# A change to a kernel

A Trainium2 kernel in Tile for eight cores. Each change is traced through the code before it is run; then its result is given, and at the end why.

## The inputs

From the reference program:

~~~python
D_MODEL = 1024
BATCH = 1
SEQ = 2048
DEPTH = 1
CHUNK = 64
ATTN_HEADS = 16
ATTN_KV_HEADS = 2
HEAD_DIM = 64
WINDOW = 128
WINDOW_CHUNKS = WINDOW // CHUNK
ROPE_THETA = 500000.0
ROT_DIM = HEAD_DIM // 4
SSD_EXPAND = 2
SSD_INNER = SSD_EXPAND * D_MODEL
SSD_HEAD_DIM = 64
SSD_HEADS = SSD_INNER // SSD_HEAD_DIM
SSD_GROUPS = 4
SSD_STATE = 128
CONV_WIDTH = 4
N_BRANCHES = 2
ATTN_Q = ATTN_HEADS * HEAD_DIM
ATTN_KV = ATTN_KV_HEADS * HEAD_DIM
SSD_BC = SSD_GROUPS * SSD_STATE
CONV_DIM = SSD_INNER + 2 * SSD_BC
IN_WIDTHS = (ATTN_Q, ATTN_KV, ATTN_KV, ATTN_Q, SSD_INNER, CONV_DIM, SSD_HEADS, N_BRANCHES * D_MODEL)
IN_DIM = sum(IN_WIDTHS)
DEEPNORM_ALPHA = (2.0 * DEPTH) ** 0.25
DEEPNORM_BETA = (8.0 * DEPTH) ** -0.25
LN_EPS = 1e-5
RMS_EPS = 1e-5
DT_MIN = 1e-3
DT_MAX = 1e-1
kernel_name = 'hybrid_swa_sink_ssd_gated_merge_layer'
_drawn_inputs = setup_float32
def setup_float32(seed: int = 0) -> dict:
    key = jax.random.key(0)
    ks = jax.random.split(key, 20)
    f32 = jnp.float32
    nrm = lambda k, shape, s: jax.random.normal(k, shape, f32) * s
    u = jax.random.uniform(ks[10], (DEPTH, SSD_HEADS), f32)
    dt0 = jnp.exp(u * (math.log(DT_MAX) - math.log(DT_MIN)) + math.log(DT_MIN))
    dt_bias = dt0 + jnp.log(-jnp.expm1(-dt0))
    a_log = jnp.log(jax.random.uniform(ks[11], (DEPTH, SSD_HEADS), f32, 1.0, 16.0))
    return {
        'x': nrm(ks[0], (BATCH, SEQ, D_MODEL), 1.0),
        'c': nrm(ks[1], (BATCH, D_MODEL), 1.0),
        'w_ada': nrm(ks[2], (DEPTH, D_MODEL, 3 * D_MODEL), D_MODEL ** -0.5),
        'b_ada': nrm(ks[3], (DEPTH, 3 * D_MODEL), 0.02),
        'w_in': nrm(ks[4], (DEPTH, D_MODEL, IN_DIM), D_MODEL ** -0.5),
        'b_qkv': nrm(ks[5], (DEPTH, ATTN_Q + 2 * ATTN_KV), 0.02),
        'b_merge': nrm(ks[6], (DEPTH, N_BRANCHES * D_MODEL), 0.02),
        'attn_sinks': nrm(ks[7], (DEPTH, ATTN_HEADS), 1.0),
        'conv_w': nrm(ks[8], (DEPTH, CONV_WIDTH, CONV_DIM), CONV_WIDTH ** -0.5),
        'conv_b': nrm(ks[9], (DEPTH, CONV_DIM), 0.02),
        'dt_bias': dt_bias,
        'a_log': a_log,
        'd_skip': 1.0 + nrm(ks[12], (DEPTH, SSD_HEADS), 0.1),
        'ssd_norm_w': 1.0 + nrm(ks[13], (DEPTH, SSD_INNER), 0.1),
        'w_branch_attn': nrm(ks[14], (DEPTH, ATTN_Q, D_MODEL), ATTN_Q ** -0.5 * DEEPNORM_BETA),
        'w_branch_ssd': nrm(ks[15], (DEPTH, SSD_INNER, D_MODEL), SSD_INNER ** -0.5 * DEEPNORM_BETA),
        'w_out': nrm(ks[16], (DEPTH, D_MODEL, D_MODEL), D_MODEL ** -0.5 * DEEPNORM_BETA),
        'ln_g': 1.0 + nrm(ks[17], (DEPTH, D_MODEL), 0.1),
        'ln_b': nrm(ks[18], (DEPTH, D_MODEL), 0.02),
    }
def setup_float32(seed=0):
    import zlib
    import numpy as np
    out = dict(_drawn_inputs(seed))
    spreads = {}
    factors = {'b_ada': 8.0,
     'b_qkv': 37.167,
     'b_merge': 8.0,
     'attn_sinks': 34.538,
     'conv_b': 8.0,
     'd_skip': 8.0,
     'ssd_norm_w': 5.277,
     'ln_b': 2.925}
    for name, (base, spread) in spreads.items():
        noise = np.random.default_rng([zlib.crc32(name.encode()), seed]).standard_normal(out[name].shape)
        drawn = base * np.exp(spread * noise) if base else spread * noise
        out[name] = __import__('jax').numpy.asarray(drawn.astype(out[name].dtype))
    for name, factor in factors.items():
        out[name] = (out[name] * factor).astype(out[name].dtype)
    return out
def setup_inputs():
    return {k: jnp.asarray(v).astype(jnp.bfloat16) for k, v in setup_float32(0).items()}
~~~

## The kernel

This version passes the check below. Parts that the changes do not touch are left out, as marked.

~~~python
import math
import numpy as np
import concourse.bass as bass
from concourse.replica_groups import get_cc_xor_peer_info
from concourse import mybir
BF = mybir.dt.bfloat16
F32 = mybir.dt.float32
ACTF = mybir.ActivationFunctionType
ALU = mybir.AluOpType
AX = mybir.AxisListType
D = 1024
C_Q, C_K, C_V, C_GA, C_Z, C_X, C_DT, C_MG = 0, 1024, 1152, 1280, 2304, 4352, 7424, 7456
ALPHA = 2.0 ** 0.25
LN_EPS = 1e-5
RMS_EPS = 1e-5
ALL = [list(range(8))]
def input_shard_spec():
    ax = ("core_a", "core_b", "hbm")
    return {"w_ada": (None, None, ax), "b_ada": (None, ax)}
def _consts():
    import ml_dtypes
    i = np.arange(128)
    ident = (i[:, None] == i[None, :]).astype(np.float32)
    triu = (i[:, None] <= i[None, :]).astype(np.float32)
    low = (i[:, None] > i[None, :]).astype(np.float32)
    cm = np.concatenate([ident, triu, low], axis=1).astype(ml_dtypes.bfloat16)
    inv = 500000.0 ** (-np.arange(8, dtype=np.float32) / 8)
    pos = (np.arange(2048 + 128) - 128).astype(np.float32)
    ang = pos[:, None] * inv[None, :]
    c, s = np.cos(ang), np.sin(ang)
    rope = np.concatenate([c, c, s, s], axis=1).astype(np.float32)
# ... lines 32 to 34 left out
    flags[0, :, 1] = -1e30
    return cm, rope, flags.reshape(8 * 128, 2)
def kernel(tc, ins, outs):
    nc = tc.nc
    out = outs[0]
    V, S, G, T = nc.vector, nc.scalar, nc.gpsimd, nc.tensor
    x, w_in = ins["x"], ins["w_in"]
    cm_np, rope_np, flags_np = _consts()
    cm_d = nc.inline_tensor(cm_np, name="cmasks")
    rope_d = nc.inline_tensor(rope_np, name="ropetab")
    flags_d = nc.inline_tensor(flags_np, name="flagtab")
    pid = nc.partition_id()
    from contextlib import ExitStack
    with ExitStack() as es:
        cp = es.enter_context(tc.tile_pool(name="const", bufs=1))
        wp = es.enter_context(tc.tile_pool(name="wstream", bufs=4))
        rp = es.enter_context(tc.tile_pool(name="rot", bufs=2))
        pg = es.enter_context(tc.tile_pool(name="psg", bufs=4, space=bass.MemoryType.PSUM))
        pw = es.enter_context(tc.tile_pool(name="psw", bufs=2, space=bass.MemoryType.PSUM))
        def pst(shape, dt=F32, name="g"):
            return pg.tile(shape, dt, name=name, tag="g")
        def psw(shape, dt=F32, name="w"):
            return pw.tile(shape, dt, name=name, tag="w")
        A = nc.scalar.dma_start
        Y = nc.sync.dma_start
        c_sb = cp.tile([128, 8], BF, name="c_sb")
        bada = cp.tile([1, 384], BF, name="bada")
        wada = cp.tile([128, 8, 384], BF, name="wada", tag="s_wada")
        cm = cp.tile([128, 384], BF, name="cm")
        xr = cp.tile([128, 3, D], BF, name="xr")
        rows1 = cp.tile([120, 128], BF, name="rows1")
        rows2 = cp.tile([32, 128], BF, name="rows2")
        bqkv = cp.tile([128, 1280], BF, name="bqkv")
        hp = cp.tile([128, 2, 32], BF, name="hp")
        flg = cp.tile([128, 2], F32, name="flg")
        cs = cp.tile([128, 4, 2, 16], F32, name="cs")
        wdt = cp.tile([128, 8, 32], BF, name="wdt")
        Y(out=c_sb[:], in_=ins["c"][0, :].rearrange("(p k) -> p k", k=8))
        Y(out=bada[:], in_=ins["b_ada"][:, :])
        for h in range(2):
            Y(out=wada[:, 4 * h:4 * h + 4, :], in_=ins["w_ada"][0].rearrange("(p k) n -> p k n", k=8)[:, 4 * h:4 * h + 4, :])
        A(out=xr[:, 1, :], in_=x[0, bass.ds(pid * 256, 128), :])
        A(out=xr[:, 2, :], in_=x[0, bass.ds(pid * 256 + 128, 128), :])
        A(out=xr[64:128, 0, :], in_=x[0, bass.ds(((pid * 2 + 15) % 16) * 128 + 64, 64), :])
        A(out=cm[:], in_=cm_d[:, :])
        nhalf = cp.tile([128, 8], F32, name="nhalf")
        G.memset(nhalf[:], -0.5)
        G.dma_start(out=rows1[0:96, :], in_=ins["conv_w"][0].rearrange("k (f c) -> (k f) c", c=128))
        G.dma_start(out=rows1[96:120, :], in_=ins["conv_b"][0].rearrange("(f c) -> f c", c=128))
        warm = cp.tile([128, 1], F32, name="warm")
        G.memset(warm[:], 1.0)
        G.tensor_tensor(warm[:], warm[:], nhalf[:, 0:1], op=ALU.pow)
        for i, nm in enumerate(["dt_bias", "a_log"]):
            G.dma_start(out=hp[:, i, :], in_=ins[nm][0:1, :].broadcast_to([128, 32]))
        A(out=wdt[:], in_=w_in[0, :, C_DT:C_DT + 32].rearrange("(k p) n -> p k n", p=128))
        G.dma_start(out=flg[:], in_=flags_d[bass.ds(pid * 128, 128), :])
        Y(out=rows2[0:16, :], in_=ins["b_merge"][0].rearrange("(f c) -> f c", c=128))
        Y(out=rows2[16:32, :], in_=ins["ssd_norm_w"][0].rearrange("(f c) -> f c", c=128))
        ident, triu, low = cm[:, 0:128], cm[:, 128:256], cm[:, 256:384]
        def wtile(src, n=512, after=None):
            w = wp.tile([128, 8, 512], BF, name="wchunk", tag="w")
            d = nc.sync.dma_start(out=w[:, :, 0:n], in_=src.rearrange("(k p) n -> p k n", p=128))
            if after is not None:
                tc.add_manual_dep(
                    d.ins, after.ins.name,
                    mybir.DependencyInfo(mybir.DependencyClass.Sync, mybir.DependencyReason.DATA),
                    reason="weights queue behind the ada exchange")
            return w
        def wload(c0, n=512, after=None):
            return wtile(w_in[0, :, c0:c0 + n], n, after)
        ones = cp.tile([128, 128], BF, name="ones")
        V.memset(ones[:], 1.0)
        hot = cp.tile([128, 512], BF, name="hot")
        V.memset(hot[:], 0.0)
        ps_hot = pst([128, 512], name="ps_hot")
        def warm_pe(n, src):
            for _ in range(n):
                T.matmul(ps_hot[:], ones[:], src, start=True, stop=True)
        warm_pe(8, hot[:])
        two = cp.tile([1, 1], BF, name="two")
        V.memset(two[:], 2.0)
        def after(a, b, why):
            tc.add_manual_dep(
                a.ins, b.ins.name,
                mybir.DependencyInfo(mybir.DependencyClass.NoSync, mybir.DependencyReason.DATA), reason=why)
        tc_ = cp.tile([128, 8], F32, name="tc_")
        sc = cp.tile([128, 8], BF, name="sc")
        ps_ada = [pst([128, 1], name="ps_ada") for _ in range(3)]
        mine = cp.tile([128, 3], F32, name="mine")
        with tc.high_priority():
            S.activation(tc_[:], c_sb[:], ACTF.Tanh, scale=0.5)
            sc_i = V.scalar_tensor_tensor(sc[:], tc_[:], 1.0, c_sb[:], op0=ALU.add, op1=ALU.mult)
            for h in range(2):
                for i in range(3):
                    isl = slice(i * 128, (i + 1) * 128)
                    if h == 0:
                        T.matmul(ps_ada[i][:], bada[:, isl], two[:], start=True, stop=False)
                    for k in range(4 * h, 4 * h + 4):
                        ada_i = T.matmul(ps_ada[i][:], wada[:, k, isl], sc[:, k:k + 1], start=False, stop=(k == 7))
            for i in range(3):
                mine_i = V.tensor_scalar(mine[:, i:i + 1], ps_ada[i][:], 0.5, None, op0=ALU.mult)
        after(T.matmul(ps_hot[:], ones[:], wada[:, 0:2, 0:256], start=True, stop=True), ada_i, "the ada exchange first")
        warm_pe(6, wada[:, 0:2, 0:256])
        every = cp.tile([128, 8, 3], F32, name="every")
        with tc.collective(replica_groups=ALL, shared_outs=[every[:]], sems=1) as cc:
            (recv,) = cc.sems
            inc = cc.remote_dma_broadcast_einops(every[:], mine[:], remote_sem=recv, repeat="R p f -> S p R f")
            sent_i = cc.last_trigger
            gate = cp.tile([1, 1], F32, name="gate")
            gate_i = G.memset(gate[:], 0.0)
            after(gate_i, sent_i, "the ada exchange first")
            cc.wait_inc(recv, inc, acquire=[every[:]])
        xn = cp.tile([128, 3, D], BF, name="xn", tag="s_xn")
        st = cp.tile([128, 3, 2, 6], F32, name="st")
        mv = cp.tile([128, 3, 2], F32, name="mv")
        rs = cp.tile([128, 3], F32, name="rs")
        rows = [slice(64, 128), slice(0, 128), slice(0, 128)]
        def root(t):
            r = rows[t]
            g = G.tensor_tensor(rs[r, t:t + 1], rs[r, t:t + 1], nhalf[r, 0:1], op=ALU.pow)
            after(g, gate_i, "the ada exchange first")
            return g
        eps = cp.tile([128, 1], F32, name="eps")
        V.memset(eps[:], LN_EPS)
        sx = cp.tile([128, 3], F32, name="sx")
        jk = rp.tile([128, D], BF, name="jk", tag="th", bufs=2)
        S.activation(jk[:], xr[:, 1, :], ACTF.Copy, accum_out=sx[:, 0:1])
        S.activation(mv[:, 1, 0:1], sx[:, 0:1], ACTF.Copy, scale=1.0 / D)
        S.activation(sx[:, 1:2], sx[:, 0:1], ACTF.Copy, scale=-1.0 / (D * 32))
        jk = rp.tile([128, D], BF, name="jk", tag="th", bufs=2)
        S.activation(jk[:], xr[:, 1, :], ACTF.Square, scale=1.0 / 32, bias=sx[:, 1:2], accum_out=sx[:, 2:3])
        S.activation(rs[:, 1:2], sx[:, 2:3], ACTF.Identity, bias=eps[:, 0:1])
        warm_pe(5, jk[:, 0:512])
        root(1)
        nmr = cp.tile([128, 1], F32, name="nmr")
        for t in (2, 0):
            r = rows[t]
            for hh in range(2):
                b = V.bn_stats(st[r, t, hh, :], xr[r, t, hh * 512:(hh + 1) * 512])
                after(b, mine_i, "the ada exchange first")
            V.bn_aggr(mv[r, t, :], st[r, t, :, :].rearrange("p a b -> p (a b)"))
            V.tensor_scalar(rs[r, t:t + 1], mv[r, t, 1:2], LN_EPS, None, op0=ALU.add)
            pow_i = root(t)
        V.tensor_scalar(nmr[:], mv[:, 1, 0:1], rs[:, 1:2], -1.0, op0=ALU.mult, op1=ALU.mult)
        S.activation(xn[:, 1, 0:512], xr[:, 1, 0:512], ACTF.Identity, bias=nmr[:, 0:1], scale=rs[:, 1:2])
        for t in (2, 1, 0):
            r, c0 = rows[t], 512 if t == 1 else 0
            xn_i = V.tensor_scalar(xn[r, t, c0:], xr[r, t, c0:], mv[r, t, 0:1], rs[r, t:t + 1], op0=ALU.subtract, op1=ALU.mult)
        hp2 = cp.tile([128, 2, 32], BF, name="hp2")
        d = G.dma_start(out=hp2[:, 0, :], in_=ins["d_skip"][0:1, :].broadcast_to([128, 32]))
        after(d, pow_i, "the norm first")
        d = G.dma_start(out=hp2[:, 1, 0:16], in_=ins["attn_sinks"][0:1, :].broadcast_to([128, 16]))
        after(d, pow_i, "the norm first")
        for i in range(2):
            d = G.dma_start(out=cs[:, 2 * i:2 * i + 2], in_=rope_d[bass.ds(pid * 256 + 64 + i * 64, 256), :].rearrange("(t p) (a b) -> p t a b", p=128, a=2))
            after(d, pow_i, "the norm first")
        pp = cp.tile([128, 152], BF, name="pp")
        psr = pst([128, 120], BF, name="psr")
        T.transpose(psr[:], rows1[:], ident[0:120, 0:120])
        after(V.tensor_scalar(pp[:, 0:120], psr[:], 0.5, None, op0=ALU.mult), xn_i, "the norm first")
        wconv = pp[:, 0:96].rearrange("p (k f) -> p k f", k=4)
        wcf = cp.tile([128, 120], F32, name="wcf")
        V.tensor_copy(wcf[:], pp[:, 0:120])
        psr2 = pst([128, 32], BF, name="psr2")
        T.transpose(psr2[:], rows2[:], ident[0:32, 0:32])
        after(V.tensor_copy(pp[:, 120:152], psr2[:]), xn_i, "the norm first")
        bmg = cp.tile([128, 16], F32, name="bmg")
        V.tensor_scalar(bmg[:], pp[:, 120:136], 0.5, None, op0=ALU.mult)
        nw = pp[:, 136:152]
        hT = cp.tile([128, 8, 384], BF, name="hT")
        xps = [
            psw([128, 2, 512], BF, name="xps") if kk < 2 else pst([128, 2, 512], BF, name="xps") for kk in range(4)]
        for t in (2, 1, 0):
            r = rows[t]
            for k in range(8):
                T.transpose(xps[k // 2][:, k % 2, t * 128 + r.start:(t + 1) * 128], xn[r, t, k * 128:(k + 1) * 128], ident[r, r])
        ss = cp.tile([128, 16], F32, name="ss")
        adf = every[:].rearrange("p r i -> p (r i)")
        V.tensor_scalar(ss[:, 8:16], adf[:, 8:16], 1.0, None, op0=ALU.add)
        for k, dve in ((4, 1), (6, 0), (0, 1), (7, 0), (1, 1), (5, 0), (2, 1), (3, 1)):
            src = xps[k // 2][:, k % 2, 64:384]
            if dve:
                V.tensor_scalar(hT[:, k, 64:384], src, ss[:, 8 + k:9 + k], adf[:, k:k + 1], op0=ALU.mult, op1=ALU.add)
            else:
                S.activation(hT[:, k, 64:384], src, ACTF.Identity, bias=adf[:, k:k + 1], scale=ss[:, 8 + k:9 + k])
        V.tensor_scalar(hT[:, :, 125:128], hT[:, :, 125:128], flg[:, 0:1], None, op0=ALU.mult)
        def xbc_proj(w, j, f=None, eng=None, dst=None):
            p = pst([128, 259], name="ps_u")
            for k in range(8):
                T.matmul(p[:], w[:, k, j * 128:(j + 1) * 128], hT[:, k, 125:384], start=(k == 0), stop=(k == 7))
            u = rp.tile([128, 260], BF, name="u", tag="u", bufs=8)
            S.copy(u[:, 0:259], p[:])
            if f is None:
                return u
            acc = rp.tile([128, 256], F32, name="acc", tag="acc", bufs=4)
            S.activation(acc[:], p[:, 0:256], ACTF.Identity, scale=wcf[:, f:f + 1], bias=wcf[:, 96 + f:97 + f])
            for k in range(1, 4):
                (eng or V).scalar_tensor_tensor(acc[:], u[:, k:k + 256], wcf[:, k * 24 + f:k * 24 + f + 1], acc[:], op0=ALU.mult, op1=ALU.add)
            th = rp.tile([128, 512], F32, name="th", tag="th", bufs=2)
            S.activation(th[:, 0:256], acc[:], ACTF.Tanh)
            if dst is not None:
                V.scalar_tensor_tensor(dst, th[:, 0:256], 1.0, acc[:], op0=ALU.add, op1=ALU.mult)
                return None
            xT = rp.tile([128, 256], BF, name="xT", tag="xT", bufs=8)
            V.scalar_tensor_tensor(xT[:], th[:, 0:256], 1.0, acc[:], op0=ALU.add, op1=ALU.mult)
            return xT
        BT = cp.tile([128, 4, 256], BF, name="BT")
        CT = cp.tile([128, 4, 256], BF, name="CT")
        dtr = cp.tile([128, 2, 32], F32, name="dtr")
        ea = cp.tile([128, 32], F32, name="ea")
        dab = cp.tile([128, 2, 32], F32, name="dab")
        dt = cp.tile([128, 2, 32], F32, name="dt")
        adt = cp.tile([128, 2, 32], BF, name="adt")
        E = cp.tile([128, 8, 32], F32, name="E")
        W = cp.tile([128, 3, 32], F32, name="W")
        def dt_stage1():
            ps_dt = [pst([128, 512], name="ps_dt") for _ in range(2)]
            for _ in range(6):
                T.matmul(ps_dt[0][:], ident, xn[:, 2, 0:512], start=True, stop=True)
            for i, k in enumerate((4, 6, 0, 7, 1, 5, 2, 3)):
                for t in range(2):
                    T.matmul(ps_dt[t][:, 0:32], hT[:, k, 128 + t * 128:256 + t * 128], wdt[:, k, :], start=(i == 0), stop=(i == 7))
            for t in range(2):
                V.tensor_tensor(dtr[:, t, :], ps_dt[t][:, 0:32], hp[:, 0, :], op=ALU.add)
            S.activation(ea[:], hp[:, 1, :], ACTF.Exp)
            S.activation(dab[:], dtr[:], ACTF.Abs)
            S.activation(dab[:], dab[:], ACTF.Exp, scale=-1.0)
            S.activation(dab[:], dab[:], ACTF.Ln, bias=1.0)
            V.scalar_tensor_tensor(dt[:], dtr[:], 0.0, dab[:], op0=ALU.max, op1=ALU.add)
            V.scalar_tensor_tensor(adt[:], dt[:], -1.0, ea[:].unsqueeze(1).broadcast_to([128, 2, 32]), op0=ALU.mult, op1=ALU.mult)
        def dt_stage2():
# ... lines 266 to 269 left out
            ]
            for i, terms in enumerate(prog):
                for j, (m, t) in enumerate(terms):
                    T.matmul(ps_c[:, i, :], m, adt[:, t, :], start=(j == 0), stop=(j == len(terms) - 1))
            S.activation(E[:], ps_c[:], ACTF.Exp)
            V.tensor_tensor(W[:, 0, :], dt[:, 0, :], E[:, 2, :], op=ALU.mult)
            V.tensor_tensor(W[:, 1, :], dt[:, 0, :], E[:, 5, :], op=ALU.mult)
            V.tensor_tensor(W[:, 2, :], dt[:, 1, :], E[:, 3, :], op=ALU.mult)
        anchor = gate_i
        wB = wload(C_X + 2048, after=anchor)
        wC = wload(C_X + 2560, after=anchor)
        wX = [wload(C_X, after=anchor)]
        dt_stage1()
        for i in range(8):
            if i == 4:
                dt_stage2()
            xbc_proj(wB if i < 4 else wC, i % 4, 16 + i, G if i in () else V, (BT if i < 4 else CT)[:, i % 4, :])
        us = {0: [xbc_proj(wX[0], j, j) for j in range(4)]}
        xs = cp.tile([128, 2, 2048], BF, name="xs", tag="s_xs")
        xw0 = cp.tile([128, 2048], BF, name="xw0", tag="s_xw0")
        send1 = cp.tile([128, 8, 264], BF, name="send1", tag="s_send1")
        yd = cp.tile([128, 2, 2048], BF, name="yd", tag="s_yd")
        def bc(ap, n=64):
            return ap.unsqueeze(2).broadcast_to([128, ap.shape[1], n])
        def hview(ap):
            return ap.rearrange("p (h c) -> p h c", c=64)
        def xs_tok(g, us4):
            p = pst([128, 2, 512], BF, name="ps_xt")
            for j in range(4):
                for t in range(2):
                    T.transpose(p[:, t, j * 128:(j + 1) * 128], us4[j][:, t * 128:(t + 1) * 128], ident)
            S.copy(xs[:, :, g * 512:(g + 1) * 512], p[:])
        tm = cp.tile([128, 16, 256], BF, name="tm")
        wM = []
        def mg_load():
            wM.append(wload(C_MG + len(wM) * 512, after=anchor if not wM else None))
        def mg_proj(fs):
            for f in fs:
                p = pst([128, 256], name="ps_mg")
                for k in range(8):
                    T.matmul(p[:], wM[f // 4][:, k, f % 4 * 128:(f % 4 + 1) * 128], hT[:, k, 128:384], start=(k == 0), stop=(k == 7))
                S.activation(tm[:, f, :], p[:], ACTF.Tanh, scale=0.5, bias=bmg[:, f:f + 1])
        def mklh(g, t, eng):
            lh = rp.tile([128, 8, 128], BF, name="lh", tag="lh", bufs=3)
            eng.tensor_tensor(lh[:], low.unsqueeze(1).broadcast_to([128, 8, 128]), bc(adt[:, t, g * 8:g * 8 + 8], 128), op=ALU.mult)
            return lh
        def decay(g, t, lh):
            pd = psw([128, 8, 128], name="ps_df")
            for h in range(8):
                T.matmul(pd[:, h, :], lh[:, h, :], triu, start=True, stop=True)
            dec = rp.tile([128, 8, 128], BF, name="dec", tag="dec", bufs=2)
            S.activation(dec[:], pd[:], ACTF.Exp)
            M = rp.tile([128, 8, 128], BF, name="M", tag="M", bufs=2)
            V.tensor_tensor(M[:], dec[:], cbm[:, t, g, :].unsqueeze(1).broadcast_to([128, 8, 128]), op=ALU.mult)
            return M
        def xscaled(g):
            hs = slice(g * 8, g * 8 + 8)
            xsg = [hview(xs[:, t, g * 512:(g + 1) * 512]) for t in range(2)]
            wt, xd = [], []
            for t in range(2):
                xt = rp.tile([128, 512], BF, name="xwt", tag="xwt", bufs=3)
                V.tensor_tensor(hview(xt[:]), xsg[t], bc(W[:, 1 + t, hs]), op=ALU.mult)
                xdt = rp.tile([128, 512], BF, name="xdt", tag="xdt", bufs=2)
                G.tensor_tensor(hview(xdt[:]), xsg[t], bc(dt[:, t, hs]), op=ALU.mult)
                wt.append(xt)
                xd.append(xdt)
            return wt, xd
        def state(g, wt):
            p = pst([128, 512], name="ps_st")
            for t in range(2):
                T.matmul(p[:], Bt[:, t, g, :], wt[t][:], start=(t == 0), stop=(t == 1))
            return S.copy(send1[:, 2 * g:2 * g + 2, 0:256], p[:].rearrange("p (a b) -> p a b", a=2))
        def ydiag(g, t, M, xdt):
            p = pst([128, 512], name="ps_yd")
            for h in range(8):
                T.matmul(p[:, h * 64:(h + 1) * 64], M[:, h, :], xdt[:, h * 64:(h + 1) * 64], start=True, stop=True)
            S.copy(yd[:, t, g * 512:(g + 1) * 512], p[:])
        mg_load()
        mg_proj(range(4))
        lhs = {0: [mklh(0, t, G) for t in range(2)]}
        Bt = cp.tile([128, 2, 4, 128], BF, name="Bt")
# ... lines 351 to 355 left out
        cbm = cp.tile([128, 2, 4, 128], BF, name="cbm")
        cbx = cp.tile([128, 4, 128], BF, name="cbx")
        for t in range(2):
            p = pst([128, 4, 128], name="ps_cb")
            for g in range(4):
                T.matmul(p[:, g, :], BT[:, g, t * 128:(t + 1) * 128], CT[:, g, t * 128:(t + 1) * 128], start=True, stop=True)
            V.tensor_tensor(cbm[:, t, :, :], p[:], triu.unsqueeze(1).broadcast_to([128, 4, 128]), op=ALU.mult)
        p = pst([128, 4, 128], name="ps_cb")
        for g in range(4):
            T.matmul(p[:, g, :], BT[:, g, 0:128], CT[:, g, 128:256], start=True, stop=True)
        S.copy(cbx[:], p[:])
        def rope(psv, dst, t, nh, dup=False):
            ex = (lambda ap: ap.unsqueeze(2).broadcast_to([128, nh, 2, ap.shape[2]])) if dup else (lambda ap: ap)
            m1 = rp.tile([128, 8, 16], F32, name="m1", tag="m1", bufs=2)
            m2 = rp.tile([128, 8, 16], F32, name="m2", tag="m2", bufs=2)
            V.tensor_tensor(m1[:, 0:nh, :], psv, cs[:, t, 0:1, :].broadcast_to([128, nh, 16]), op=ALU.mult)
            V.tensor_tensor(m2[:, 0:nh, :], psv, cs[:, t, 1:2, :].broadcast_to([128, nh, 16]), op=ALU.mult)
            a1, a2, b1, b2 = m1[:, 0:nh, 0:8], m1[:, 0:nh, 8:16], m2[:, 0:nh, 0:8], m2[:, 0:nh, 8:16]
            lo, hi = (dst[:, :, :, 0:8], dst[:, :, :, 8:16]) if dup else (dst[:, :, 0:8], dst[:, :, 8:16])
            V.tensor_tensor(lo, ex(a1), ex(b2), op=ALU.subtract)
            V.tensor_tensor(hi, ex(a2), ex(b1), op=ALU.add)
        kT = cp.tile([128, 2, 320], BF, name="kT")
        vw = cp.tile([128, 4, 128], BF, name="vw")
        kds = []
        kwin = [(64, 0, 0), (192, 1, 2), (256, 3, 3)]
        def kv_proj():
            for t0, ti, wi in kwin:
                p = pst([128, 256], name="ps_k")
                T.matmul(p[:], ones[0:1, :], bqkv[0:1, 1024:1280], start=True, stop=False)
                for k in range(8):
                    T.matmul(p[:], hT[:, k, t0:t0 + 128], wkv[:, k, 0:256], start=False, stop=(k == 7))
                kd = rp.tile([128, 2, 2, 64], BF, name="kd", tag="kd", bufs=3)
                pv = p[:, 0:128].rearrange("p (g d) -> p g d", g=2)
                S.copy(kd[:, :, :, 16:64], pv[:, :, 16:64].unsqueeze(2).broadcast_to([128, 2, 2, 48]))
                S.copy(vw[:, wi, :], p[:, 128:256])
                rope(pv[:, :, 0:16], kd, ti, 2, dup=True)
                kds.append(kd)
                if wi == 0:
# ... lines 394 to 397 left out
        def q_part(hh, t):
            if hh == 0:
                qsb.append(rp.tile([128, D], BF, name="qsb", tag="lh", bufs=3))
            w = wq[hh]
            p = pst([128, 512], name="ps_q")
            bias = bqkv[:, hh * 512:(hh + 1) * 512]
            if hh == 0:
                T.matmul(p[:], ones[0:1, :], bias[0:1, :], start=True, stop=False)
            for k in range(8):
                T.matmul(p[:], hT[:, k, 128 + t * 128:256 + t * 128], w[:, k, :], start=(hh == 1 and k == 0), stop=(k == 7))
            pv = p[:].rearrange("p (h d) -> p h d", d=64)
            qv = qsb[t][:, hh * 512:(hh + 1) * 512].rearrange("p (h d) -> p h d", d=64)
            if hh == 0:
                S.copy(qv[:, :, 16:64], pv[:, :, 16:64])
                rope(pv[:, :, 0:16], qv, t + 2, 8)
            else:
                bv = bias.rearrange("p (h d) -> p h d", d=64)
                m0 = rp.tile([128, 8, 16], F32, name="m0", tag="m0", bufs=2)
                V.tensor_tensor(m0[:], pv[:, :, 0:16], bv[:, :, 0:16], op=ALU.add)
                V.tensor_tensor(qv[:, :, 16:64], pv[:, :, 16:64], bv[:, :, 16:64], op=ALU.add)
                rope(m0[:], qv, t + 2, 8)
        gb = cp.tile([128, D], BF, name="gb")
        gcol = cp.tile([128, 8], BF, name="gcol")
        grow = nc.dram_tensor("grow", [8, 128], BF)
        for g in range(4):
            if g == 2:
                after(V.tensor_scalar(gcol[:], adf[:, 16:24], 0.25 / ALPHA, None, op0=ALU.mult), late_i, "load late")
                d = Y(out=bqkv[:], in_=ins["b_qkv"][0:1, :].broadcast_to([128, 1280]))
                after(d, late_i, "load late")
                Y(out=grow[:, :].rearrange("r p -> p r"), in_=gcol[:])
            if g < 3:
                wX.append(wload(C_X + (g + 1) * 512))
                if g < 2:
                    mg_load()
            else:
                wkv = wload(C_K, 256)
                wq = [wload(C_Q), wload(C_Q + 512)]
            Ms = [decay(g, t, lhs[g][t]) for t in range(2)]
            nxt = []
# ... lines 437 to 443 left out
            if g < 3:
# ... lines 445 to 448 left out
                lhs[g + 1] = [mklh(g + 1, t, G) for t in range(2)]
            else:
                q_part(0, 1)
            late_i = state(g, wt)
# ... lines 453 to 458 left out
        for g in range(4):
            gs = slice(g * 512, (g + 1) * 512)
            G.tensor_tensor(hview(xw0[:, gs]), hview(xs[:, 0, gs]), bc(W[:, 0, g * 8:g * 8 + 8]), op=ALU.mult)
        recv1 = cp.tile([128, 8, 264], BF, name="recv1", tag="s_recv1")
# ... lines 463 to 474 left out
        qT = cp.tile([128, 2, 8, 128], BF, name="qT", tag="s_qT")
        ga = cp.tile([128, 8, 256], BF, name="ga", tag="s_ga")
        wga = {}
        def ga_proj(cchunk, js=range(4)):
            if cchunk not in wga:
                wga[cchunk] = wload(C_GA + cchunk * 512)
            w = wga[cchunk]
            for j in js:
                p = pst([128, 256], name="ps_ga")
                for k in range(8):
                    T.matmul(p[:], w[:, k, j * 128:(j + 1) * 128], hT[:, k, 128:384], start=(k == 0), stop=(k == 7))
                th = rp.tile([128, 512], F32, name="th", tag="th", bufs=2)
                S.activation(th[:, 0:256], p[:], ACTF.Tanh, scale=0.5)
                V.scalar_tensor_tensor(ga[:, cchunk * 4 + j, :], th[:, 0:256], 1.0, p[:], op0=ALU.add, op1=ALU.mult)
        ga_proj(0)
        for t in range(2):
            p = pst([128, 8, 128], BF, name="ps_qt")
            for j in range(8):
                T.transpose(p[:, j, :], qsb[t][:, j * 128:(j + 1) * 128], ident)
            (S.copy if t else V.tensor_copy)(qT[:, t, :, :], p[:])
        send2 = cp.tile([128, 8, 256], BF, name="send2", tag="s_wada")
        cur = cp.tile([128, 256], F32, name="cur")
        G.memset(cur[:], 0.0)
        G.memset(send2[:, 0, :], 0.0)
        for j in range(7):
            dj = recv1[:, j, 256:264].bitcast(F32)
            G.tensor_tensor(hview(cur[:]), hview(cur[:]), bc(dj), op=ALU.mult)
            G.tensor_tensor(cur[:], cur[:], recv1[:, j, 0:256], op=ALU.add)
            scan_i = G.tensor_copy(send2[:, j + 1, :], cur[:])
        recv2 = cp.tile([128, 8, 256], BF, name="recv2", tag="s_recv2")
# ... lines 505 to 508 left out
        Y(out=gb[:], in_=grow[:, :].flatten().unsqueeze(0).broadcast_to([128, D]))
        wo = cp.tile([128, 8, D], BF, name="wo")
        for hh in range(2):
            d = nc.sync.dma_start(out=wo[:, :, hh * 512:(hh + 1) * 512], in_=ins["w_out"][0, :, hh * 512:(hh + 1) * 512].rearrange("(k p) n -> p k n", p=128))
            tc.add_manual_dep(
                d.ins, late_i.ins.name,
                mybir.DependencyInfo(mybir.DependencyClass.Sync, mybir.DependencyReason.DATA),
                reason="load late")
        sz = cp.tile([128, 2, 2048], BF, name="sz", tag="s_xn")
        def z_proj(g):
            w = wload(C_Z + g * 512)
            gs = slice(g * 512, (g + 1) * 512)
            for t in range(2):
                p = pst([128, 512], name="ps_z")
                for k in range(8):
                    T.matmul(p[:], hT[:, k, 128 + t * 128:256 + t * 128], w[:, k, :], start=(k == 0), stop=(k == 7))
                th = rp.tile([128, 512], F32, name="th", tag="th", bufs=2)
                S.activation(th[:], p[:], ACTF.Tanh, scale=0.5)
                V.scalar_tensor_tensor(sz[:, t, gs], th[:], 1.0, p[:], op0=ALU.add, op1=ALU.mult)
        yaT = cp.tile([128, 8, 256], BF, name="yaT")
        sink = hp2[:, 1, 0:16].rearrange("p (j e) -> p e j", e=2)
        nsink = cp.tile([128, 2, 8], F32, name="nsink")
        V.tensor_scalar(nsink[:], sink, -1.0, None, op0=ALU.mult)
        mx = cp.tile([128, 2, 2, 8], F32, name="mx")
        nm = cp.tile([128, 2, 2, 8], F32, name="nm")
        den = cp.tile([128, 2, 2, 8], F32, name="den")
        esk = cp.tile([128, 2, 2, 8], F32, name="esk")
        def scores(t):
            ps = [psw([128, 8, 128], name="ps_s") for _ in range(2)]
            for j in range(8):
                for e in range(2):
                    for c in range(2):
                        T.matmul(
                            ps[e][64 * c:64 * c + 64, j, :], qT[64 * e:64 * e + 64, t, j, 64 * c:64 * c + 64],
                            kT[64 * e:64 * e + 64, j // 4, t * 128 + c * 64:128 + t * 128 + c * 64], start=True, stop=True)
            return ps
        def softmax(t, e, p):
            if t == 0:
                V.tensor_scalar(p[0:64, :, 0:64], p[0:64, :, 0:64], flg[0:64, 1:2], None, op0=ALU.add)
            m, n, d, k_ = mx[:, t, e, :], nm[:, t, e, :], den[:, t, e, :], esk[:, t, e, :]
            V.tensor_reduce(m, p[:], axis=AX.X, op=ALU.max)
            V.scalar_tensor_tensor(n, m, -0.125, nsink[:, e, :], op0=ALU.mult, op1=ALU.min)
            P = rp.tile([128, 8, 128], BF, name="P", tag="dec", bufs=2)
            for j in range(8):
                S.activation(P[:, j, :], p[:, j, :], ACTF.Exp, scale=0.125, bias=nm[:, t, e, j:j + 1], accum_out=den[:, t, e, j:j + 1])
            V.tensor_tensor(k_, sink[:, e, :], n, op=ALU.add)
            S.activation(k_, k_, ACTF.Exp)
            V.tensor_tensor(d, d, k_, op=ALU.add)
            V.reciprocal(d, d)
            (V if t == 0 else G).tensor_tensor(P[:], P[:], d.unsqueeze(2).broadcast_to([128, 8, 128]), op=ALU.mult)
            return P
        def ptrans(P, eng):
            p2 = pst([128, 8, 128], BF, name="ps_pt")
            for j in range(8):
                T.transpose(p2[:, j, :], P[:, j, :], ident)
            pt = rp.tile([128, 8, 128], BF, name="PT", tag="lh", bufs=3)
            (S.copy if eng is S else V.tensor_copy)(pt[:], p2[:])
            return pt
        def attv(t, PT):
            p = psw([128, 8, 128], name="ps_av")
            for g in range(2):
                for c in range(2):
                    for e in range(2):
                        T.matmul(
                            p[64 * e:64 * e + 64, 4 * g:4 * g + 4, 64 * c:64 * c + 64], vw[:, 2 * t + c, 64 * g:64 * g + 64],
                            PT[e][:, 4 * g:4 * g + 4, 64 * c:64 * c + 64], start=True, stop=True)
            return V.tensor_tensor(yaT[:, :, t * 128:(t + 1) * 128], p[:], ga[:, :, t * 128:(t + 1) * 128], op=ALU.mult)
        def gate_factors(g):
            gs = slice(g * 512, (g + 1) * 512)
            for t in range(2):
                G.tensor_tensor(yd[:, t, gs], yd[:, t, gs], xs[:, t, gs], op=ALU.add)
                V.tensor_tensor(yd[:, t, gs], yd[:, t, gs], sz[:, t, gs], op=ALU.mult)
                after(G.tensor_tensor(hview(sz[:, t, gs]), hview(sz[:, t, gs]), bc(E[:, t, g * 8:g * 8 + 8]), op=ALU.mult), scan_i, "the scan first")
        r2f = recv2[:].rearrange("p a b -> p (a b)")
        init1 = cp.tile([128, 2048], BF, name="init1", tag="s_send1")
        ssq = cp.tile([128, 2, 4], F32, name="ssq")
        rr = cp.tile([128, 2, 4], F32, name="rr")
        def ssd_off(t, g):
            gs = slice(g * 512, (g + 1) * 512)
            p = pst([128, 512], name="ps_off")
            if t == 0:
                T.matmul(p[:], CT[:, g, 0:128], r2f[:, gs], start=True, stop=True)
            else:
                T.matmul(p[:], CT[:, g, 128:256], init1[:, gs], start=True, stop=False)
                T.matmul(p[:], cbx[:, g, :], xw0[:, gs], start=False, stop=True)
            V.tensor_tensor(sz[:, t, gs], p[:], sz[:, t, gs], op=ALU.mult)
            V.tensor_tensor(sz[:, t, gs], sz[:, t, gs], yd[:, t, gs], op=ALU.add)
            junk = rp.tile([128, 512], BF, name="junk", tag="junk", bufs=1)
            S.activation(junk[:], sz[:, t, gs], ACTF.Square, accum_out=ssq[:, t, g:g + 1])
        def ssd_rms(t):
            V.tensor_scalar(rr[:, t, :], ssq[:, t, :], 1.0 / 2048, RMS_EPS, op0=ALU.mult, op1=ALU.add)
            pi = G.tensor_tensor(rr[:, t, :], rr[:, t, :], nhalf[:, 0:4], op=ALU.pow)
            for g in range(4):
                gs = slice(g * 512, (g + 1) * 512)
                V.tensor_scalar(sz[:, t, gs], sz[:, t, gs], rr[:, t, g:g + 1], None, op0=ALU.mult)
            return pi
        def ssd_trans(t):
            for g2 in range(2):
                p = pst([128, 8, 128], BF, name="ps_yt")
                for j in range(8):
                    T.transpose(p[:, j, :], sz[:, t, g2 * 1024 + j * 128:g2 * 1024 + (j + 1) * 128], ident)
                if g2 == 0:
                    V.tensor_tensor(ysT[:, 0:8, t * 128:(t + 1) * 128], p[:], nw[:, 0:8].unsqueeze(2).broadcast_to([128, 8, 128]), op=ALU.mult)
                else:
                    for j in range(8):
                        S.activation(ysT[:, 8 + j, t * 128:(t + 1) * 128], p[:, j, :], ACTF.Copy, scale=nwf[:, 8 + j:9 + j])
        nwf = cp.tile([128, 16], F32, name="nwf")
# ... lines 616 to 649 left out
        ysT = cp.tile([128, 16, 256], BF, name="ysT", tag="s_xs")
        m1t = cp.tile([128, 8, 256], BF, name="m1t", tag="s_recv1")
        wba = [wtile(ins["w_branch_attn"][0, :, q4 * 512:(q4 + 1) * 512]) for q4 in range(2)]
        wbs = {}
        def attn_branch(q4, js=range(4)):
            for j in js:
                f = q4 * 4 + j
                p = pst([128, 256], name="ps_a")
                for k in range(8):
                    T.matmul(p[:], wba[q4][:, k, j * 128:(j + 1) * 128], yaT[:, k, :], start=(k == 0), stop=(k == 7))
                V.scalar_tensor_tensor(m1t[:, f, :], tm[:, f, :], 1.0, p[:], op0=ALU.add, op1=ALU.mult)
# ... lines 661 to 669 left out
        lngb = cp.tile([128, 2, D], BF, name="lngb")
# ... lines 671 to 676 left out
        mT = cp.tile([128, 8, 256], BF, name="mT", tag="s_qT")
        def ssd_branch(t, q4, j0=0, nj=4):
            ts = slice(t * 128, (t + 1) * 128)
            p = pst([128, nj, 128], name="ps_b")
            for j in range(j0, j0 + nj):
                for k in range(16):
                    T.matmul(p[:, j - j0, :], wbs[q4, k // 8][:, k % 8, j * 128:(j + 1) * 128], ysT[:, k, ts], start=(k == 0), stop=(k == 15))
            f0 = q4 * 4 + j0
            ms = rp.tile([128, nj, 128], F32, name="ms", tag="th", bufs=2)
            V.scalar_tensor_tensor(ms[:], tm[:, 8 + f0:8 + f0 + nj, ts], 1.0, p[:], op0=ALU.add, op1=ALU.mult)
            V.tensor_tensor(mT[:, f0:f0 + nj, ts], ms[:], m1t[:, f0:f0 + nj, ts], op=ALU.add)
        def out_tile(t):
            ps = [pst([128, 512], name="ps_o"), pst([128, 256], name="ps_o"), psw([128, 256], name="ps_o")]
            st2 = rp.tile([128, 3, 6], F32, name="st2", tag="st2", bufs=2)
            mv2 = rp.tile([128, 2], F32, name="mv2", tag="mv2", bufs=2)
            rs2 = rp.tile([128, 2], F32, name="rs2", tag="rs2", bufs=2)
            reg = [(0, 512), (512, 768), (768, 1024)]
            def acc(i, ks):
                c0, c1 = reg[i]
                o_ = ps[i][:]
                res = t == 1 and i > 0
                if ks[0] == 0 and res:
                    T.matmul(o_, ident, xr[:, 1 + t, c0:c1], start=True, stop=False)
                for k in ks:
                    T.matmul(o_, mT[:, k, t * 128:(t + 1) * 128], wo[:, k, c0:c1], start=(k == 0 and not res), stop=(k == 7))
                if ks[-1] == 7:
                    if not res:
                        V.tensor_tensor(o_, o_, xr[:, 1 + t, c0:c1], op=ALU.add)
                    V.bn_stats(st2[:, i, :], o_)
# ... lines 706 to 712 left out
            os_ = [rp.tile([128, n], BF, name="o", tag=f"o{t}", bufs=D // n) for _ in range(D // n)]
# ... lines 714 to 733 left out
                    def incr(ranks):
                        return sum(
                            get_cc_xor_peer_info(arm.logical ^ r, r, node_id_4=arm.node_id_4).peer_dma_mask.bit_count()
                            for r in ranks)
# ... lines 738 to 753 left out
        orecv = [
            [(i * 512, 512, (i, i), cp.tile([128, 8, 512], BF, name=f"or0{i}", tag=tg)) for i, tg in enumerate(["s_yd", "s_xn"])],
            [(i * 256, 256, (2 + i, 6 + i), cp.tile([128, 8, 256], BF, name=f"or1{i}", tag=tg)) for i, tg in enumerate(["s_xw0", "s_ga", "s_recv2", "s_send1"])],
# ... lines 757 to 763 left out
~~~

## The check

Each version is built for the chip and then run in the instruction-level simulator with its race detector on. The run must end, and the outputs must be finite and agree with the reference within bounds. A version can fail by a data race, a semaphore race, a deadlock, NaN or inf, wrong values, a read of memory that it has not written, or a refusal by the build. The simulator fills memory that was never written with NaN and refuses most reads of bytes that still belong to an earlier tile. Tile gives a tile its slot at its first write; tiles of one tag take their slots in the order in which the code first writes them, while other ready work may be reordered; a deadlock over slots is found when the kernel is built.

## Change 1, to the kernel above

~~~diff
--- before.py
+++ after.py
@@ -70,11 +70,17 @@
         cs = cp.tile([128, 4, 2, 16], F32, name="cs")
         wdt = cp.tile([128, 8, 32], BF, name="wdt")
         Y(out=c_sb[:], in_=ins["c"][0, :].rearrange("(p k) -> p k", k=8))
-        Y(out=bada[:], in_=ins["b_ada"][:, :])
         for h in range(2):
             Y(out=wada[:, 4 * h:4 * h + 4, :], in_=ins["w_ada"][0].rearrange("(p k) n -> p k n", k=8)[:, 4 * h:4 * h + 4, :])
+        Y(out=bada[:], in_=ins["b_ada"][:, :])
         A(out=xr[:, 1, :], in_=x[0, bass.ds(pid * 256, 128), :])
-        A(out=xr[:, 2, :], in_=x[0, bass.ds(pid * 256 + 128, 128), :])
+        tw = cp.tile([128, 1], F32, name="tw")
+        V.memset(tw[:], 0.0)
+        table_i = S.activation(tw[:], tw[:], ACTF.Tanh)
+        x2_i = A(out=xr[:, 2, :], in_=x[0, bass.ds(pid * 256 + 128, 128), :])
+        tc.add_manual_dep(
+            x2_i.ins, table_i.ins.name,
+            mybir.DependencyInfo(mybir.DependencyClass.NoSync, mybir.DependencyReason.DATA), reason="the table first")
         A(out=xr[64:128, 0, :], in_=x[0, bass.ds(((pid * 2 + 15) % 16) * 128 + 64, 64), :])
         A(out=cm[:], in_=cm_d[:, :])
         nhalf = cp.tile([128, 8], F32, name="nhalf")
@@ -91,17 +97,20 @@
         Y(out=rows2[0:16, :], in_=ins["b_merge"][0].rearrange("(f c) -> f c", c=128))
         Y(out=rows2[16:32, :], in_=ins["ssd_norm_w"][0].rearrange("(f c) -> f c", c=128))
         ident, triu, low = cm[:, 0:128], cm[:, 128:256], cm[:, 256:384]
-        def wtile(src, n=512, after=None):
+        def wtile(src, n=512, after=None, parts=1):
             w = wp.tile([128, 8, 512], BF, name="wchunk", tag="w")
-            d = nc.sync.dma_start(out=w[:, :, 0:n], in_=src.rearrange("(k p) n -> p k n", p=128))
-            if after is not None:
+            for i in range(parts):
+                cl = slice(i * n // parts, (i + 1) * n // parts)
+                d = nc.sync.dma_start(out=w[:, :, cl], in_=src[:, cl].rearrange("(k p) n -> p k n", p=128))
+                if after is None:
+                    continue
                 tc.add_manual_dep(
                     d.ins, after.ins.name,
                     mybir.DependencyInfo(mybir.DependencyClass.Sync, mybir.DependencyReason.DATA),
                     reason="weights queue behind the ada exchange")
             return w
-        def wload(c0, n=512, after=None):
-            return wtile(w_in[0, :, c0:c0 + n], n, after)
+        def wload(c0, n=512, after=None, parts=1):
+            return wtile(w_in[0, :, c0:c0 + n], n, after, parts)
         ones = cp.tile([128, 128], BF, name="ones")
         V.memset(ones[:], 1.0)
         hot = cp.tile([128, 512], BF, name="hot")
@@ -127,10 +136,10 @@
             for h in range(2):
                 for i in range(3):
                     isl = slice(i * 128, (i + 1) * 128)
-                    if h == 0:
-                        T.matmul(ps_ada[i][:], bada[:, isl], two[:], start=True, stop=False)
                     for k in range(4 * h, 4 * h + 4):
-                        ada_i = T.matmul(ps_ada[i][:], wada[:, k, isl], sc[:, k:k + 1], start=False, stop=(k == 7))
+                        T.matmul(ps_ada[i][:], wada[:, k, isl], sc[:, k:k + 1], start=(k == 0), stop=False)
+                    if h == 1:
+                        ada_i = T.matmul(ps_ada[i][:], bada[:, isl], two[:], start=False, stop=True)
             for i in range(3):
                 mine_i = V.tensor_scalar(mine[:, i:i + 1], ps_ada[i][:], 0.5, None, op0=ALU.mult)
         after(T.matmul(ps_hot[:], ones[:], wada[:, 0:2, 0:256], start=True, stop=True), ada_i, "the ada exchange first")
@@ -140,9 +149,6 @@
             (recv,) = cc.sems
             inc = cc.remote_dma_broadcast_einops(every[:], mine[:], remote_sem=recv, repeat="R p f -> S p R f")
             sent_i = cc.last_trigger
-            gate = cp.tile([1, 1], F32, name="gate")
-            gate_i = G.memset(gate[:], 0.0)
-            after(gate_i, sent_i, "the ada exchange first")
             cc.wait_inc(recv, inc, acquire=[every[:]])
         xn = cp.tile([128, 3, D], BF, name="xn", tag="s_xn")
         st = cp.tile([128, 3, 2, 6], F32, name="st")
@@ -151,8 +157,8 @@
         rows = [slice(64, 128), slice(0, 128), slice(0, 128)]
         def root(t):
             r = rows[t]
-            g = G.tensor_tensor(rs[r, t:t + 1], rs[r, t:t + 1], nhalf[r, 0:1], op=ALU.pow)
-            after(g, gate_i, "the ada exchange first")
+            g = G.tensor_scalar(rs[r, t:t + 1], mv[r, t, 1:2], LN_EPS, -0.5, op0=ALU.add, op1=ALU.pow)
+            after(g, sent_i, "the ada exchange first")
             return g
         eps = cp.tile([128, 1], F32, name="eps")
         V.memset(eps[:], LN_EPS)
@@ -163,23 +169,24 @@
         S.activation(sx[:, 1:2], sx[:, 0:1], ACTF.Copy, scale=-1.0 / (D * 32))
         jk = rp.tile([128, D], BF, name="jk", tag="th", bufs=2)
         S.activation(jk[:], xr[:, 1, :], ACTF.Square, scale=1.0 / 32, bias=sx[:, 1:2], accum_out=sx[:, 2:3])
-        S.activation(rs[:, 1:2], sx[:, 2:3], ACTF.Identity, bias=eps[:, 0:1])
+        S.activation(mv[:, 1, 1:2], sx[:, 2:3], ACTF.Copy)
         warm_pe(5, jk[:, 0:512])
         root(1)
         nmr = cp.tile([128, 1], F32, name="nmr")
+        V.tensor_scalar(nmr[:], mv[:, 1, 0:1], rs[:, 1:2], -1.0, op0=ALU.mult, op1=ALU.mult)
+        S.activation(xn[:, 1, :], xr[:, 1, :], ACTF.Identity, bias=nmr[:, 0:1], scale=rs[:, 1:2])
         for t in (2, 0):
             r = rows[t]
             for hh in range(2):
                 b = V.bn_stats(st[r, t, hh, :], xr[r, t, hh * 512:(hh + 1) * 512])
                 after(b, mine_i, "the ada exchange first")
+                if (t, hh) == (2, 0):
+                    gate_i = b
             V.bn_aggr(mv[r, t, :], st[r, t, :, :].rearrange("p a b -> p (a b)"))
-            V.tensor_scalar(rs[r, t:t + 1], mv[r, t, 1:2], LN_EPS, None, op0=ALU.add)
             pow_i = root(t)
-        V.tensor_scalar(nmr[:], mv[:, 1, 0:1], rs[:, 1:2], -1.0, op0=ALU.mult, op1=ALU.mult)
-        S.activation(xn[:, 1, 0:512], xr[:, 1, 0:512], ACTF.Identity, bias=nmr[:, 0:1], scale=rs[:, 1:2])
-        for t in (2, 1, 0):
-            r, c0 = rows[t], 512 if t == 1 else 0
-            xn_i = V.tensor_scalar(xn[r, t, c0:], xr[r, t, c0:], mv[r, t, 0:1], rs[r, t:t + 1], op0=ALU.subtract, op1=ALU.mult)
+        for t in (2, 0):
+            r = rows[t]
+            xn_i = V.tensor_scalar(xn[r, t, :], xr[r, t, :], mv[r, t, 0:1], rs[r, t:t + 1], op0=ALU.subtract, op1=ALU.mult)
         hp2 = cp.tile([128, 2, 32], BF, name="hp2")
         d = G.dma_start(out=hp2[:, 0, :], in_=ins["d_skip"][0:1, :].broadcast_to([128, 32]))
         after(d, pow_i, "the norm first")
@@ -204,7 +211,7 @@
         hT = cp.tile([128, 8, 384], BF, name="hT")
         xps = [
             psw([128, 2, 512], BF, name="xps") if kk < 2 else pst([128, 2, 512], BF, name="xps") for kk in range(4)]
-        for t in (2, 1, 0):
+        for t in (1, 2, 0):
             r = rows[t]
             for k in range(8):
                 T.transpose(xps[k // 2][:, k % 2, t * 128 + r.start:(t + 1) * 128], xn[r, t, k * 128:(k + 1) * 128], ident[r, r])
@@ -276,7 +283,7 @@
             V.tensor_tensor(W[:, 1, :], dt[:, 0, :], E[:, 5, :], op=ALU.mult)
             V.tensor_tensor(W[:, 2, :], dt[:, 1, :], E[:, 3, :], op=ALU.mult)
         anchor = gate_i
-        wB = wload(C_X + 2048, after=anchor)
+        wB = wload(C_X + 2048, after=anchor, parts=2)
         wC = wload(C_X + 2560, after=anchor)
         wX = [wload(C_X, after=anchor)]
         dt_stage1()
~~~

### Trace

1. Hunks in order.
 - Load hunk: the `bada` load goes behind the two `wada` loads on the sync queue. A new tile `tw` [128,1] F32 gets a memset on `V` and an in-place Tanh on `S`, and the `xr[:, 2, :]` load gets a NoSync edge behind that Tanh.
 - `wtile`/`wload` gain `parts`; one weight load may become several column slices of one tile of tag "w".
 - Ada matmuls: the bias matmul goes from first to last in each of the three `ps_ada` groups.
 - The `gate` tile and its memset go.
 - `root` becomes one `G.tensor_scalar` from `mv` to `rs`, with its edge on `sent_i`.
 - Norm of tile 1: the variance goes to `mv[:, 1, 1:2]`; `nmr` moves up; `S` writes all of `xn[:, 1, :]`; `gate_i` becomes a `bn_stats`.
 - Transpose order becomes (1, 2, 0).
 - `wB` is loaded in 2 parts.

2. Is `tw` written before it is read, and can the new edge close a cycle? `V.memset(tw[:], 0.0)` writes all 128 partitions, and the Tanh reads those bytes and writes them back. The edge makes the x2 load follow the Tanh; both are issued from the scalar engine, so NoSync needs no cross-engine wait. The Tanh needs only the memset, which has no inputs. The chain memset, Tanh, x2 load has no way back. Nothing later in the printed code reads `tw`, so its value does not matter.

3. Does the later `bada` load starve anyone? Its reader is now the last matmul of each group. `bada[:, isl]` and the load are tracked by tile, so the matmul waits for the load's completion rather than its place in the queue. That distinction counts, because the Trainium skill's DMA page says that completion is not FIFO per issuing engine.

4. Ada accumulation, by hand. For h=0, i=0: k=0 has `start=(k == 0)` True, k=1..3 have False; then i=1 and i=2 likewise. For h=1, i=0: k=4..7 with False, then `T.matmul(ps_ada[i][:], bada[:, isl], two[:], start=False, stop=True)`. Three groups are open at once. Would one group's start clear another's bits? Each `ps_ada` tile is its own `pst` tile, and PSUM tiles are padded to one bank, so three groups lie in three banks. The skill's PSUM page gives the clear as the bank of the output times the written quadrants; the groups stay apart.
 The output of a K=1 matmul is [128,1], the same elements as k=0 set, so the bias is added. Shapes: `bada[:, isl]` is [1,128] and `two` is [1,1]. The value is 2b + W·(1+tanh)c, halved at `mine`, as before. `two` is written by `V.memset(two[:], 2.0)`.

5. The K=1 matmul uses fewer rows than the K=128 matmul before it in the same bank: could they collide as different row tiles? Both start at row 0, and both write a full 128 columns of output. The full-height matmul occupies every row group, the one for row 0 among them, so the K=1 matmul has no disjoint row tile to run in beside it. The skill also has matmuls start and complete in program order. The suspicion closes on the start partition 0 of `bada` and `two`.

6. `ada_i` is now assigned only when h == 1; its last value is the bias matmul of i=2, the last of all. The `ps_hot` matmul after it keeps a valid edge. Reads at `mine` come after `stop=True` for each i.

7. Removal of `gate`. Its users were `root` and `anchor`. `root` now has `after(g, sent_i, ...)`. `sent_i` is the trigger that the memset followed with the same kind of edge, and the roots are on the same engine `G` as that memset. `cc.wait_inc(recv, inc, acquire=[every[:]])` remains, and `every` is read in `adf`. No increment or wait went with the memset. No printed line reads `gate` itself.

8. `root` operands. `G.tensor_scalar(rs[r, t:t + 1], mv[r, t, 1:2], LN_EPS, -0.5, op0=ALU.add, op1=ALU.pow)` is SBUF to SBUF with no PSUM; pow on this engine already runs in the `warm` line. The Trainium skill does not say which ALU ops a GpSimd tensor_scalar takes, so a little doubt stays. The result is (var + eps)^-0.5.
 Who writes `mv[:, t, 1]`? For t=1, `S.activation(mv[:, 1, 1:2], sx[:, 2:3], ACTF.Copy)`; for t=2 and 0, `bn_aggr` on rows `r`, before `root(t)`. For t=0, rows 64..127 are written and the same rows read. The variance in `sx[:, 2:3]` is the sum of (x/32 - mean/32)^2, which is 1024 squares over 1024: correct, and eps is now added once. The old `+ LN_EPS` lines and the Identity bias are both gone, so it is not doubled.

9. Norm order on `V`. `nmr` needs `rs[:, 1:2]` from `root(1)`, which follows `sent_i`, which reads `mine`, which is written on `V`. Could `nmr` sit before `mine` on `V` and hang? That would violate dependencies the scheduler has: `mine` -> send -> root -> `nmr`. The `mine` lines are also traced earlier under high priority. The `bn_stats` have `after(b, mine_i, ...)` and depend on nothing that follows them.

10. Coverage of `xn`. t=1: `S` writes columns 0..1023 with rs·x - mean·rs. t=2: `V` writes all columns; t=0: rows 64..127, all columns. The removed half on `V` for t=1 is therefore covered. `xn_i` is the t=0 subtraction, defined before use; the `pp` evacuations behind it are not needed by `xn`, so no cycle forms.

11. `gate_i = b` when `(t, hh) == (2, 0)`: the first trip, always taken. `anchor = gate_i` comes later. Weight loads then wait with Sync on that `bn_stats`, which needs the x2 load and `mine_i`. It depends on no weight chunk, so no loop forms. The weights may now move before the send, which alters time only: their tiles share no bytes with `every` or `mine`.

12. `parts`. For parts=2, n=512: slices 0:256 and 256:512; source [1024,256] becomes [128,8,256], equal to `w[:, :, cl]`. For parts=1, n=512: 0:512; for `wkv` n=256: 0:256. `continue` skips only the edge. `wB` j=0,1 read columns 0..255 and j=2,3 the rest; both DMAs are tracked writers. The slot is taken at the first part; both parts precede `wC`, so "w" order holds. The first four tiles need no release.

13. Transposes. t=1 writes columns 128:256, t=2 256:384, t=0 64:128 of each half: disjoint. Even counts at even starts keep bf16 pairs in aligned words. The row-tile change to t=0 now follows t=2, k=7 in bank 3 with k=0 in bank 0. For a bank to see both, six further transposes lie between, and bank 3 is reached again at k=6. Slots: `ps_hot` and three `ps_ada` fill the four "g" slots; all end before `psr`, `psr2` and two `xps` need them. The last `ps_hot` use, `warm_pe(5, jk[:, 0:512])`, needs `jk`, `ones` and the earlier `ps_hot` matmuls.

14. Weighing. No fault was found. The riskiest new access is the read of `mv[r, t, 1:2]` by `root`, closed by the `ACTF.Copy` write for t=1 and `bn_aggr` for the others. What is left is the legality of add-then-pow on GpSimd and the edge to `sent_i` drawn outside the collective block. Neither has a line against it. The forecast is a pass.

Verdict before the run: it passes the check (chance of passing: 86 in 100).

### Result

The version was refused by the build.

~~~text
AssertionError: tensor_scalar on nc.gpsimd: op0=add and op1=pow must each be one of bypass, add, subtract, mult, max, min, is_equal, is_gt, is_ge, is_le, is_lt, the Pool engine's TENSOR_SCALAR op set (neuron-cc: NCC_IXCG966 "Instruction engine check failed (Pool)"; a bit-vector op pair is a Vector-engine-only form there, NCC_IBIR766). not_equal and the bit-vector ops run on nc.vector.tensor_scalar; divide, pow, mod and abs_max on neither engine's tensor_scalar
~~~

## Trying a fix

The message refuses `op0=add` with `op1=pow` in a `tensor_scalar` on `nc.gpsimd`: each must be in the Pool set it lists, and `pow` is not. `add` is in that set, so `pow` alone is the offence. The only printed match is the new line of `root`, `g = G.tensor_scalar(rs[r, t:t + 1], mv[r, t, 1:2], LN_EPS, -0.5, op0=ALU.add, op1=ALU.pow)`. Its first call, `root(1)`, already traces it. Step 8 rested on the `warm` line, but that line is a `tensor_tensor` pow. A repair must add epsilon once and raise to -0.5, each in a form that its engine takes. `eps` already holds `LN_EPS` and `nhalf` holds -0.5, so two `tensor_tensor` operations inside `root` serve all three tiles and keep the root on Pool. The message offers no engine on which `tensor_scalar` could do `pow`.

~~~diff
--- before.py
+++ after.py
@@ -158,5 +158,7 @@
         def root(t):
             r = rows[t]
-            g = G.tensor_scalar(rs[r, t:t + 1], mv[r, t, 1:2], LN_EPS, -0.5, op0=ALU.add, op1=ALU.pow)
+            e = G.tensor_tensor(rs[r, t:t + 1], mv[r, t, 1:2], eps[r, 0:1], op=ALU.add)
+            after(e, sent_i, "the ada exchange first")
+            g = G.tensor_tensor(rs[r, t:t + 1], rs[r, t:t + 1], nhalf[r, 0:1], op=ALU.pow)
             after(g, sent_i, "the ada exchange first")
             return g
~~~

The pow returns to the `tensor_tensor` form of the passing kernel, and the add is a form used on Pool elsewhere. `eps` is assigned and written before `root(1)`, and all operands are F32 columns on the same partitions. The add writes `rs` before the pow reads it, and Tile orders the two. No tile or space is added. The remaining risk is a fault elsewhere in the change that the early build refusal hid, such as the edges to `sent_i` outside the collective block. Chance of passing: 85 in 100.

The patched version passed the check.

The run confirms that the refusal came from `pow` in the `tensor_scalar` and that no second fault lay behind it for the check; the patched version was not run on a chip. The patch cures the fault. It gives up only the single-instruction root. The second `after` is redundant, since the pow follows the add by data. The add could also stand as a GpSimd `tensor_scalar` with `add` alone.

## Why change 1 failed

The rule that decides the case comes from the message: whether an ALU op is legal depends on both the instruction and the engine, and GpSimd's `tensor_scalar` does not take the power. The passing kernel was protected by its choice of instruction: each printed power is a `G.tensor_tensor` with the exponent read from `nhalf`, and in the norms epsilon was added beforehand by a separate instruction.

On a chip. The build refuses this version, so no program exists and nothing reaches a chip.

The trace in hindsight. Step 8 went wrong. It quoted the failing line and kept a little doubt, but leaned on "pow on this engine already runs in the `warm` line". That line is `G.tensor_tensor(warm[:], warm[:], nhalf[:, 0:1], op=ALU.pow)`, another instruction; it shows nothing about `tensor_scalar`. The same printed code held a hint: each `pow` on `G` was a `tensor_tensor` against `nhalf`, a whole tile filled with -0.5, where an immediate would have been simpler. The op list came to the reader with the message, so the printed code could raise the doubt and not prove it. Step 14 named this legality as one of two things left, yet it called the read of `mv[r, t, 1:2]` the riskiest new access, and the forecast stayed at 86. The other thing left, the edge to `sent_i` from outside the collective block, stayed in the patched version, which passed.

Step 13 is also loose: with banks numbered by `k // 2`, t=0 does return to bank 3 at k=6 after six transposes, as stated. But it takes that spacing as a closing reason without a rule for it. The run of the patched version shows no fault there.

To carry over. When a change puts an ALU op into another instruction or onto another engine, as a fusion of two instructions does, check each ALU op against the op set of that engine and that instruction; `pow` working in a GpSimd `tensor_tensor` does not make it legal in a GpSimd `tensor_scalar`.
